# A change to a kernel

A Trainium2 kernel in Tile for eight cores. Each change is traced through the code before it is run; then its result is given, and at the end why.

## The inputs

From the reference program:

~~~python
D_MODEL = 1024
BATCH = 1
SEQ = 1024
DEPTH = 2
HEAD_DIM = 64
N_A_LAYERS = DEPTH // 2
N_B_LAYERS = DEPTH - N_A_LAYERS
MEM_LEN = 256
MEM_HEADS = 4
MEM_W = MEM_HEADS * HEAD_DIM
CONV_W = D_MODEL - MEM_W
CONV_K = 31
NSA_HEADS = (D_MODEL - MEM_W) // HEAD_DIM
NSA_W = NSA_HEADS * HEAD_DIM
NSA_KV_GROUPS = 2
HEADS_PER_GROUP = NSA_HEADS // NSA_KV_GROUPS
CMP_L = 32
CMP_STRIDE = 16
CMP_HID = 256
SEL_L = 64
N_SEL = 16
WIN = 512
Q_BLOCK = 128
D_FF = 4 * D_MODEL
KV_W = 6 * NSA_KV_GROUPS * HEAD_DIM
A_IN_W = 2 * CONV_W + MEM_W
B_IN_W = NSA_W + MEM_W + 3 * NSA_HEADS
kernel_name = 'yoco_conformer_nsa_hybrid'
~~~

The reference program's inputs, by name, type and shape, before any split over the cores:

~~~text
x: bfloat16 [1, 1024, 1024]
mem: bfloat16 [1, 256, 1024]
norm_mix_g: bfloat16 [2, 1024]
norm_mlp_g: bfloat16 [2, 1024]
mem_norm_g: bfloat16 [1024]
w_mem_kv: bfloat16 [2, 1024, 512]
mem_q_norm_g: bfloat16 [2, 64]
mem_k_norm_g: bfloat16 [2, 64]
w_out: bfloat16 [2, 1024, 1024]
w_mlp_in: bfloat16 [2, 1024, 4096]
w_mlp_out: bfloat16 [2, 4096, 1024]
a_w_in: bfloat16 [1, 1024, 1792]
a_b_glu: bfloat16 [1, 1536]
a_dw: bfloat16 [1, 31, 768]
a_dw_b: bfloat16 [1, 768]
a_ln_g: bfloat16 [1, 768]
a_ln_b: bfloat16 [1, 768]
b_w_in: bfloat16 [1, 1024, 1060]
b_gate_b: bfloat16 [1, 36]
b_q_norm_g: bfloat16 [1, 64]
kv_norm_g: bfloat16 [1024]
w_kv: bfloat16 [1024, 768]
k_norm_g: bfloat16 [3, 64]
cmp_pe_k: bfloat16 [32, 64]
cmp_pe_v: bfloat16 [32, 64]
cmp_w1_k: bfloat16 [2048, 256]
cmp_w2_k: bfloat16 [256, 64]
cmp_w1_v: bfloat16 [2048, 256]
cmp_w2_v: bfloat16 [256, 64]
~~~

## The kernel

This version passes the check below. Parts that the changes do not touch are left out, as marked.

~~~python
import numpy as np
import ml_dtypes
from concourse import mybir
import concourse.bass as bass
F32 = mybir.dt.float32
BF = mybir.dt.bfloat16
F16 = mybir.dt.float16
I32 = mybir.dt.int32
AF = mybir.ActivationFunctionType
ALU = mybir.AluOpType
AX = mybir.AxisListType
ALL = [list(range(8))]
NEG = -1.0e30
PAD = -60000.0
def input_shard_spec():
    return {}
def _tables():
    bf = ml_dtypes.bfloat16
    q = np.arange(128)
    causal = np.where(q[None, :] <= q[:, None], 0.0, NEG)
    far = np.where(q[None, :] > q[:, None], 0.0, NEG)
    n = np.arange(64)
    t = np.arange(1024)
    cm = np.where((n[None, :] * 16 + 31 <= t[:, None]) & (n[None, :] < 63), 0.0, NEG)
    cm = cm.reshape(8, 128, 64)
# ... lines 26 to 42 left out
def kernel(tc, ins, outs):
    nc = tc.nc
    V, S, G, T = nc.vector, nc.scalar, nc.gpsimd, nc.tensor
# ... lines 46 to 53 left out
    with es:
        cp = es.enter_context(tc.sbuf_pool(name="cp", bufs=1))
        wk = es.enter_context(tc.sbuf_pool(name="wk", bufs=1))
        pp = es.enter_context(tc.psum_pool(name="pp", bufs=1))
        def big(shape=(128, 2, 512), dt=F32, name="pbig"):
            return pp.tile(list(shape), dt, tag="big", bufs=2, name=name)
        def small(shape=(128, 512), dt=F32, name="psm"):
            return pp.tile(list(shape), dt, tag="sm", bufs=3, name=name)
        def outp(shape=(128, 6, 65), dt=F32, name="po"):
            return pp.tile(list(shape), dt, tag="po", bufs=1, name=name)
        def slot(shape, dt, name):
            return cp.tile(list(shape), dt, tag="r8", bufs=13, name=name)
        def ring(shape, name):
            return slot(shape, BF, name)
        pid = nc.sync.partition_id()
        E = mybir.EngineType
        es.enter_context(tc.manual_schedule(engines={E.PE, E.Activation, E.DVE, E.Pool, E.SP}))
        def drain(*gens):
            for g in gens:
                for _ in g:
                    pass
        def weave(main, side, rate):
            acc = 0.0
            for _ in main:
                acc += rate
                while acc >= 1.0:
                    acc -= 1.0
                    next(side, None)
        x = ins["x"]
        dma = nc.sync.dma_start
        dw_rows = wk.tile([31, 768], BF, tag="q16", name="dw_rows")
        dma(out=dw_rows[:], in_=ins["a_dw"][0, :, :])
        cb = cp.tile([128, 128 * 6], BF, name="cb")
        dma(out=cb[:], in_=d_bf[:, :])
        idb = cb[:, 0:128]
        causT, farT = cb[:, 128:256], cb[:, 256:384]
        caus, far = cb[:, 384:512], cb[:, 512:640]
        onesb = cb[:, 640:768]
        hb = cp.tile([128, 384], F16, name="hb")
        dma(out=hb[:], in_=d_h[:, :])
        id16, ones16, par16 = hb[:, 0:128], hb[:, 128:256], hb[:, 256:384]
        xm = cp.tile([128, 1024], BF, tag="xm", name="xm")
        dma(out=xm[:], in_=x[0, bass.ds(pid * 128, 128), :])
        xh = cp.tile([32, 1024], BF, tag="mixT", name="xh")
        dma(out=xh[:], in_=x[0, bass.ds((pid * 128 + 992) % 1024, 32), :])
        gb = {}
        def load_g(name, ap):
            t = cp.tile([128, 1024], BF, tag="gb", bufs=2, name="g_" + name)
            dma(out=t[:], in_=ap.partition_broadcast(128))
            gb[name] = t
        load_g("mix0", ins["norm_mix_g"][0, :])
        pv_rows = cp.tile([30, 128], BF, name="pv_rows")
# ... lines 106 to 112 left out
        fl = cp.tile([128, 8], F32, name="fl")
        dma(out=fl[:], in_=d_fl[bass.ds(pid, 1), :, :].rearrange("o p f -> (o p) f"))
        dwb = wk.tile([1, 768], BF, tag="ctmp", bufs=1, name="dwb")
        dma(out=dwb[:], in_=ins["a_dw_b"][0:1, :])
        a_w = ins["a_w_in"][0, :, :].rearrange("(k p) n -> p k n", p=128)
        g_rows = cp.tile([34, 128], BF, name="g_rows")
# ... lines 119 to 123 left out
        k_rows = cp.tile([4, 64], BF, name="k_rows")
# ... lines 125 to 128 left out
        awq = cp.tile([128, 8, 256], BF, tag="r4", bufs=3, name="awq")
        dma(out=awq[:], in_=a_w[:, :, 1536:1792])
        memx = cp.tile([128, 2, 1024], BF, tag="r4", bufs=3, name="memx")
        dma(out=memx[:], in_=ins["mem"][0, :, :].rearrange("(a p) d -> p a d", p=128))
        load_g("mem", ins["mem_norm_g"][:])
        gh = cp.tile([128, 2, 64], BF, name="gh")
# ... lines 135 to 137 left out
        def load_wmk(l):
            w = slot([128, 8, 512], BF, f"wmk{l}")
            dma(out=w[:], in_=ins["w_mem_kv"][l, :, :].rearrange("(k p) n -> p k n", p=128))
            wmk.append(w)
        load_wmk(0)
        aw = []
        for i in range(3):
# ... lines 145 to 147 left out
            aw.append(w)
        gate = [None]
        def touch(w):
            if gate[0] is not None:
                G.tensor_copy(w[0:1, 0, 0:1], gate[0])
        def load_wout(l):
            v = ins["w_out"][l, :, :].rearrange("(k p) n -> p k n", p=128)
            us = []
            for i in range(2):
                w = ring([128, 4, 1024], f"wo{l}_{i}")
                if i == 0:
                    touch(w)
                dma(out=w[:], in_=v[:, 4 * i : 4 * i + 4, :])
                us.append(w)
            return us
        def load_mlp(l):
            vi = ins["w_mlp_in"][l, :, :].rearrange("(k p) n -> p k n", p=128)
            vo = ins["w_mlp_out"][l, :, :].rearrange("(f p) n -> p f n", p=128)
            wi, wo = [], []
            for i in range(8):
                w = ring([128, 8, 512], f"wi{l}_{i}")
                dma(out=w[:], in_=vi[:, :, i * 512 : (i + 1) * 512])
                wi.append(w)
            for i in range(8):
                w = ring([128, 16, 256], f"wp{l}_{i}")
                dma(out=w[:], in_=vo[:, (i % 2) * 16 : (i % 2 + 1) * 16, (i // 2) * 256 : (i // 2 + 1) * 256])
                wo.append(w)
            return wi, wo
        wo0 = load_wout(0)
        mlp0 = load_mlp(0)
        mhalf = cp.tile([128, 1], F32, name="mhalf")
        V.memset(mhalf[:], -0.5)
        def rsqrt(dst, src, eps):
            p, n = src.shape
            if n >= 8:
                ve = wk.tile([128, 8], F32, tag="rq_v", name="ve")
                V.tensor_scalar(out=ve[0:p, :], in0=src, scalar1=eps, scalar2=None, op0=ALU.add)
                yi = wk.tile([128, 8], I32, tag="rq_y", name="rq_y")
                t = wk.tile([128, 8], F32, tag="rq_t", name="rq_t")
                V.tensor_scalar(out=yi[0:p, :], in0=ve[0:p, :].bitcast(I32), scalar1=1, scalar2=-1, op0=ALU.logical_shift_right, op1=ALU.bitwise_xor)
                V.tensor_scalar_add_int(yi[0:p, :], yi[0:p, :], 0x5F3759E0)
                y = yi[0:p, :].bitcast(F32)
                for it in range(2):
                    V.tensor_tensor(out=t[0:p, :], in0=y, in1=y, op=ALU.mult)
                    V.scalar_tensor_tensor(out=t[0:p, :], in0=t[0:p, :], scalar=-0.5, in1=ve[0:p, :], op0=ALU.mult, op1=ALU.mult)
                    V.scalar_tensor_tensor(out=(dst if it == 1 else y), in0=t[0:p, :], scalar=1.5, in1=y, op0=ALU.add, op1=ALU.mult)
                return
            ve = wk.tile([128, 16], F32, tag="ve", bufs=2, name="ve")
            V.tensor_scalar(out=ve[0:p, 0:n], in0=src, scalar1=eps, scalar2=None, op0=ALU.add)
            G.tensor_tensor(out=dst, in0=ve[0:p, 0:n], in1=mhalf[0:p, :].to_broadcast([p, n]), op=ALU.pow)
        def sumsq(src, dst):
            p, n = src.shape
            jk = wk.tile([128, 1024], BF, tag="junk", bufs=2, name="jk")
            S.activation(jk[0:p, 0:n], src, AF.Square, scale=0.03125, accum_out=dst)
        def rms_of(ss):
            rs = wk.tile([128, 1], F32, tag="rs", bufs=4, name="rs")
            rsqrt(rs[0 : ss.shape[0], :], ss, 1e-6)
            return rs
        def sum_tile(n=1):
            return wk.tile([128, 4], F32, tag="ss", bufs=4, name="ss")
        def norm_split(src, rs, g):
            h32 = cp.tile([128, 1024], F32, tag="xres", bufs=2, name="h32")
            V.scalar_tensor_tensor(out=h32[:], in0=src, scalar=rs[:, :], in1=g[:, :], op0=ALU.mult, op1=ALU.mult)
            hi = wk.tile([128, 1024], F16, tag="h16", bufs=2, name="hi")
            S.copy(hi[:], h32[:])
            lo = wk.tile([128, 1024], F16, tag="junk", bufs=2, name="lo")
            G.tensor_tensor(out=lo[:], in0=h32[:], in1=hi[:], op=ALU.subtract)
            return hi, lo
        def headnorm(src3, nh, gap, out3, out_lo=None, sq=None):
            fold = len(src3.shape) == 4
            view = (lambda t: t.rearrange("p (a b) d -> p a b d", a=src3.shape[1])) if fold else (lambda t: t)
            if sq is None:
                sq = wk.tile([128, 4, 64], F32, tag="hsq", bufs=2, name="hsq")
            S.activation(view(sq[:, 0:nh, :]), src3, AF.Square, scale=0.125)
            ss = wk.tile([128, 16], F32, tag="hss", bufs=2, name="hss")
            V.tensor_reduce(out=ss[:, 0:nh], in_=sq[:, 0:nh, :], axis=AX.X, op=ALU.add)
            rs = wk.tile([128, 16], F32, tag="hrs", bufs=3, name="hrs")
            rsqrt(rs[:, 0:nh], ss[:, 0:nh], 1e-6)
            yield
            rb = rs[:, 0:nh].unsqueeze(2).to_broadcast([128, nh, 64])
            if gap is None and out_lo is None:
                V.tensor_tensor(out=(out3 if len(out3.shape) == len(src3.shape) else view(out3)), in0=src3, in1=view(rb), op=ALU.mult)
                yield
                return
            tmp = wk.tile([128, 4, 64], F32, tag="htmp", bufs=2, name="htmp")
            V.tensor_tensor(out=tmp[:, 0:nh, :], in0=src3, in1=rb, op=ALU.mult)
            if gap is not None:
                gbc = gap.unsqueeze(1).to_broadcast([128, nh, 64])
                dst = out3 if out_lo is None else tmp[:, 0:nh, :]
                V.tensor_tensor(out=dst, in0=tmp[:, 0:nh, :], in1=gbc, op=ALU.mult)
            if out_lo is not None:
                V.tensor_copy(out3, tmp[:, 0:nh, :])
                V.tensor_tensor(out=out_lo, in0=tmp[:, 0:nh, :], in1=out3, op=ALU.subtract)
            yield
        def normed(xin, rs):
            xn = wk.tile([128, 1024], F16, tag="h16", bufs=2, name="xn")
            V.tensor_scalar(out=xn[:, 0:512], in0=xin[:, 0:512], scalar1=rs[:], scalar2=None, op0=ALU.mult)
            S.activation(xn[:, 512:1024], xin[:, 512:1024], AF.Copy, scale=rs[:])
            pts = []
            for b in range(2):
                pt = small([128, 4, 128], F16, "ptn")
                for k in range(4):
                    T.transpose(pt[:, k, :], xn[:, (4 * b + k) * 128 : (4 * b + k + 1) * 128], id16)
                pts.append(pt)
            return pts
        def with_gain(pts, dst, gc):
            V.tensor_tensor(out=dst[:, 0:4, :], in0=pts[0][:], in1=gc[:, 0:4].unsqueeze(2).to_broadcast([128, 4, 128]), op=ALU.mult)
            for k in range(4):
                S.activation(dst[:, 4 + k, :], pts[1][:, k, :], AF.Copy, scale=gc[:, 4 + k : 5 + k])
        def transpose8(h, p):
            pt = small([128, 8, 128], F16, "ptr")
            for k in range(8):
                T.transpose(pt[:, k, 0:p], h[0:p, k * 128 : (k + 1) * 128], id16[0:p, 0:p])
            return pt
        km0 = cp.tile([128, 4, 256], F16, tag="km", name="km0")
        vm0 = cp.tile([128, 2, 4, 65], F16, tag="vm", name="vm0")
        kd0 = cp.tile([128, 4, 256], F16, tag="km0", name="kd0")
        G.memset(km0[64:128, :, :], 0.0)
        G.memset(km0[64:65, :, :], 1.0)
        G.memset(vm0[:, :, :, 64:65], 1.0)
        dwt = small([128, 6, 32], BF, "dwt")
        for j in range(6):
            T.transpose(dwt[:, j, 0:31], dw_rows[:, j * 128 : (j + 1) * 128], idb[0:31, 0:31])
        dwT = cp.tile([128, 6, 31], F32, name="dwT")
        V.tensor_scalar(out=dwT[:], in0=dwt[:, :, 0:31], scalar1=0.5, scalar2=None, op0=ALU.mult)
        def build(j, eng, n):
            dg = dgs[j]
            for k0 in range(0, 31, n):
                m = min(n, 31 - k0)
                if eng is S:
                    for k in range(k0, k0 + m):
                        S.activation(dg[:, k, :], idb, AF.Copy, scale=dwT[:, j, k : k + 1])
                else:
                    eng.tensor_tensor(
                        out=dg[:, k0 : k0 + m, :],
                        in0=idb.unsqueeze(1).to_broadcast([128, m, 128]),
                        in1=dwT[:, j, k0 : k0 + m].unsqueeze(2).to_broadcast([128, m, 128]),
                        op=ALU.mult,
# ... lines 286 to 298 left out
        h_h = wk.tile([128, 1024], F16, tag="h16", bufs=2, name="h_h")
        V.scalar_tensor_tensor(out=h_h[0:32, :], in0=xh[:], scalar=rs_h[0:32, :], in1=gb["mix0"][0:32, :], op0=ALU.mult, op1=ALU.mult)
        hT = cp.tile([128, 8, 160], F16, tag="hTt", bufs=2, name="hT")
        hTl = cp.tile([128, 8, 128], F16, tag="hTt", bufs=2, name="hTl")
# ... lines 303 to 307 left out
        next(bd[2])
        drain(bd[0])
        pvt = small([128, 256], BF, "pvt")
        T.transpose(pvt[:, 0:30], pv_rows[:, :], idb[0:30, 0:30])
        T.transpose(pvt[:, 32:66], g_rows[0:34, :], idb[0:34, 0:34])
        T.transpose(pvt[0:64, 66:70], k_rows[:, :], idb[0:4, 0:4])
        pv = cp.tile([128, 30], F32, name="pv")
        V.tensor_copy(pv[:], pvt[:, 0:30])
        gT = cp.tile([128, 4, 8], F32, name="gT")
        V.tensor_copy(gT[:].rearrange("p a b -> p (a b)"), pvt[:, 32:64])
        gk = cp.tile([128, 6], F32, name="gk")
        V.tensor_copy(gk[:, 0:2], pvt[:, 64:66])
        V.tensor_copy(gk[0:64, 2:6], pvt[0:64, 66:70])
        V.tensor_scalar(out=gk[:, 0:1], in0=gk[:, 0:1], scalar1=gk[:, 1:2], scalar2=0.125, op0=ALU.mult, op1=ALU.mult)
        for i in (2, 4):
            V.tensor_scalar(out=gk[0:64, i : i + 1], in0=gk[0:64, i : i + 1], scalar1=gk[0:64, i + 1 : i + 2], scalar2=0.125, op0=ALU.mult, op1=ALU.mult)
        bgh = cp.tile([128, 6], F32, name="bgh")
        V.tensor_scalar(out=bgh[:], in0=pv[:, 6:12], scalar1=0.5, scalar2=None, op0=ALU.mult)
        lnp = cp.tile([128, 12], F32, name="lnp")
        V.tensor_scalar(out=lnp[:], in0=pv[:, 18:30], scalar1=0.5, scalar2=None, op0=ALU.mult)
        mixT = cp.tile([128, 8, 128], F16, tag="mixT", name="mixT0")
        gm = cp.tile([128, 1, 64], F32, name="gm")
        V.tensor_tensor(out=gm[:], in0=gh[:, 0:1, :], in1=gh[:, 1:2, :], op=ALU.mult)
        V.tensor_scalar(out=gm[:], in0=gm[:], scalar1=0.125, scalar2=None, op0=ALU.mult)
        vT = cp.tile([128, 6, 160], F16, tag="v2", name="vT")
        pcv = big((128, 2, 512), F32, "pcv")
        pcf = pcv[:].rearrange("p a b -> p (a b)")
        bst = wk.tile([128, 3, 6], F32, tag="bst", name="bst")
        def proj(j):
            ub = small([128, 2, 160], F32, "ub")
            for b in range(2):
                for k in range(8):
                    T.matmul(ub[:, b, :], aw[j // 2][:, k, b, (j % 2) * 128 : (j % 2 + 1) * 128], hT[:, k, :], start=(b == 0 and k == 0), stop=(k == 7), skip_group_check=True)
            ua = wk.tile([128, 160], F16, tag="ua", bufs=2, name="ua")
            S.activation(ua[:], ub[:, 0, :], AF.Identity, bias=pv[:, j : j + 1])
            th = wk.tile([128, 160], F32, tag="th", bufs=2, name="th")
            S.activation(th[:], ub[:, 1, :], AF.Tanh, bias=bgh[:, j : j + 1], scale=0.5)
            V.scalar_tensor_tensor(out=vT[:, j, :], in0=th[:], scalar=1.0, in1=ua[:], op0=ALU.add, op1=ALU.mult)
            V.tensor_scalar(out=vT[:, j, 0:32], in0=vT[:, j, 0:32], scalar1=fl[:, 0:1], scalar2=None, op0=ALU.mult)
        def conv(j):
            for k in range(31):
                T.matmul(pcf[:, j * 128 : (j + 1) * 128], vT[:, j, 2 + k : 130 + k], dgs[j][:, k, :], start=False, stop=(k == 30 and j in (3, 5)), skip_group_check=True)
            if j % 2 == 1:
                V.bn_stats(out=bst[:, j // 2, :], in_=pcf[:, (j - 1) * 128 : (j + 1) * 128])
        memT = cp.tile([128, 8, 256], F16, tag="r4", bufs=3, name="memT")
        memTl = cp.tile([128, 8, 256], F16, tag="r4", bufs=3, name="memTl")
# ... lines 354 to 361 left out
        for i, dst in enumerate((memT, memTl)):
            for a in range(2):
                pt = transpose8(pair[a][i], 128)
                V.tensor_copy(dst[:, 0:4, a * 128 : (a + 1) * 128], pt[:, 0:4, :])
                S.copy(dst[:, 4:8, a * 128 : (a + 1) * 128], pt[:, 4:8, :])
            if i == 0:
                proj(0)
# ... lines 369 to 373 left out
                qm0 = wk.tile([128, 4, 2, 64], F16, tag="qm0", name="qm0")
# ... lines 375 to 380 left out
        wkvB = cp.tile([128, 8, 256], BF, tag="r4", bufs=3, name="wkvB")
        wbs = [slot([128, 8, 512], BF, f"wb{i}") for i in range(2)]
        wbg = cp.tile([128, 8, 36], BF, name="wbg")
# ... lines 384 to 388 left out
        gateb = cp.tile([128, 36], BF, name="gateb")
        dma(out=gateb[:], in_=ins["b_gate_b"][0, :].partition_broadcast(128))
        pc_t = cp.tile([128, 192], BF, name="pc_t")
# ... lines 392 to 394 left out
        for nm_ in ("k", "v"):
# ... lines 396 to 398 left out
            w = cp.tile([128, 2, 64], BF, name="w2" + nm_)
            dma(out=w[:], in_=ins["cmp_w2_" + nm_][:, :].rearrange("(k p) n -> p k n", p=128))
            w2.append(w)
        pe_rows = cp.tile([16, 2, 128], BF, name="pe_rows")
# ... lines 403 to 405 left out
        def mem_kv0():
            pms = []
            for a in range(2):
# ... lines 409 to 415 left out
                kn = wk.tile([128, 4, 3, 64], F16, tag="kn0", bufs=1, name="kn0")
# ... lines 417 to 431 left out
        def mem_kv1(km, vm):
            kn = wk.tile([128, 8, 64], F16, tag="kn", bufs=1, name="kn")
# ... lines 434 to 440 left out
            sq = cp.tile([128, 8, 64], F32, tag="r4", bufs=3, name="hsqm")
# ... lines 442 to 453 left out
        def query_copy(qt, h0, nh):
            qa = wk.tile([128, 6, 128], F16, tag="qa", bufs=2, name="qa")
            G.tensor_copy(qa[:, 0:nh, :], qt[:, h0 : h0 + nh, :])
            return qa
        def with_max(qa, nh, m):
            nm = wk.tile([128, 6], F16, tag="nm", bufs=3, name="nm")
            V.tensor_scalar(out=nm[:, 0:nh], in0=m[:, 0:nh], scalar1=PAD, scalar2=-1.0, op0=ALU.max, op1=ALU.mult)
            per = (nh + 1) // 2
            for b in range(2):
                pr = small([128, 512], F32, "pr")
                for i in range(per):
                    T.matmul(pr[64:65, i * 128 : (i + 1) * 128], nm[:, b * per + i : b * per + i + 1], id16, start=True, stop=True)
                S.copy(qa[64:65, b * per : (b + 1) * per, :].rearrange("p h q -> p (h q)"), pr[64:65, 0 : per * 128])
            return per
        def weighted(nh, qa, per, tiles, k_of, v_of, mask_of, np_, done, out=outp):
            po = out()
            pts = []
            def scores(kt):
                st = big((128, 2, 512), F32, "st")
                mk = mask_of(kt)
                for b in range(2):
                    o = st[0:np_, b, 0 : per * 128]
                    k_of(kt, b, o, qa, mk is None)
                    if mk is not None:
                        T.matmul(o, idb[0:np_, 0:np_], mk.unsqueeze(1).to_broadcast([np_, per, 128]), start=False, stop=True)
                pt = wk.tile([128, 2, 384], F16, tag="pt", bufs=3, name="pt")
                S.activation(pt[0:np_, :, 0 : per * 128], st[0:np_, :, 0 : per * 128], AF.Exp)
                pts.append(pt)
            def values(kt):
                for h in range(nh):
                    T.matmul(
                        po[:, h, :],
                        pts[kt][0:np_, h // per, (h % per) * 128 : (h % per + 1) * 128],
                        v_of(kt, h),
                        start=(kt == 0 and h == 0),
                        stop=(kt == tiles - 1),
                        skip_group_check=True,
                    )
# ... lines 492 to 501 left out
        def recip_sum(po, nh):
            rc = wk.tile([128, 6], F32, tag="rc", bufs=3, name="rc")
            V.tensor_scalar(out=rc[:, 0:nh], in0=po[:, 0:nh, 64], scalar1=1e-30, scalar2=None, op0=ALU.max)
            V.reciprocal(out=rc[:, 0:nh], in_=rc[:, 0:nh])
            return rc
        def mem_attention(l, qts, out3):
            pairs = list(zip(Kmem[l], qts))
            last = len(pairs) - 1
            m = wk.tile([128, 6], F32, tag="m6", bufs=3, name="m6")
# ... lines 511 to 521 left out
            def k_of(kt, b, o, qa, stop):
                for h in range(2):
                    for i, (kt_, q) in enumerate(pairs):
                        T.matmul(o[:, h * 128 : (h + 1) * 128], kt_[:, 2 * b + h, kt * 128 : (kt + 1) * 128], q[:, 2 * b + h, :], start=(i == 0), stop=(i == last))
            def done(po):
                rc = recip_sum(po, 4)
                V.tensor_tensor(out=out3, in0=po[:, 0:4, 0:64], in1=rc[:, 0:4].unsqueeze(2).to_broadcast([128, 4, 64]), op=ALU.mult)
            yield from weighted(4, qa, per, 2, k_of, lambda kt, h: Vmem[l][:, kt, h, :], lambda kt: None, 128, done)
        def mem_branch0():
# ... lines 531 to 533 left out
            qt0 = cp.tile([128, 4, 128], F16, name="qt0")
            V.tensor_copy(qt0[:], pqt[:])
            qth = cp.tile([128, 4, 128], F16, tag="qtm", name="qth")
# ... lines 537 to 540 left out
            mo = wk.tile([128, 4, 64], F16, tag="kk", name="mo")
# ... lines 542 to 563 left out
        for b, (c0, c1) in enumerate(((0, 512), (512, 768))):
# ... lines 565 to 588 left out
        mv_ = wk.tile([128, 2], F32, tag="mv", name="mv_")
        V.bn_aggr(out=mv_[:], in_=bst[:].rearrange("p a b -> p (a b)"))
        rl = wk.tile([128, 1], F32, tag="rl", name="rl")
        rsqrt(rl[:], mv_[:, 1:2], 1e-5)
        nb = wk.tile([128, 1], F32, tag="nb", name="nb")
        V.scalar_tensor_tensor(out=nb[:], in0=mv_[:, 0:1], scalar=-1.0, in1=rl[:], op0=ALU.mult, op1=ALU.mult)
        yn = wk.tile([128, 768], F16, tag="h16", bufs=2, name="yn")
        V.tensor_scalar(out=yn[:, 0:512], in0=pcf[:, 0:512], scalar1=mv_[:, 0:1], scalar2=rl[:], op0=ALU.subtract, op1=ALU.mult)
        S.activation(yn[:, 512:768], pcf[:, 512:768], AF.Identity, bias=nb[:], scale=rl[:])
        yy = wk.tile([128, 6, 128], F16, tag="yy", bufs=1, name="yy")
        ty = wk.tile([128, 6, 128], F16, tag="ty", bufs=1, name="ty")
# ... lines 600 to 604 left out
        for j in range(3):
            V.tensor_scalar(out=yy[:, j, :], in0=pyt[0][:, j, :], scalar1=lnp[:, j : j + 1], scalar2=lnp[:, 6 + j : 7 + j], op0=ALU.mult, op1=ALU.add)
        for j in range(3, 6):
            S.activation(yy[:, j, :], pyt[1][:, j - 3, :], AF.Identity, bias=lnp[:, 6 + j : 7 + j], scale=lnp[:, j : j + 1])
        for i in range(2):
            sl = slice(3 * i, 3 * i + 3)
            S.activation(ty[:, sl, :], yy[:, sl, :], AF.Tanh)
            V.scalar_tensor_tensor(out=mixT[:, sl, :], in0=ty[:, sl, :], scalar=1.0, in1=yy[:, sl, :], op0=ALU.add, op1=ALU.mult)
        def out_proj(wo, xin, xo, early, late):
            ss = sum_tile()
            px = big((128, 2, 512), F32, "px")
            def mm(b, k, first, last):
                mT, kk_ = k
                T.matmul(px[:, b, :], mT, wo[kk_ // 4][:, kk_ % 4, b * 512 : (b + 1) * 512], start=first, stop=last)
# ... lines 619 to 622 left out
            for b in range(2):
                for n, k in enumerate(late):
                    mm(b, k, False, n == len(late) - 1)
                cs = slice(b * 512, (b + 1) * 512)
                V.tensor_tensor(out=xo[:, cs], in0=px[:, b, :], in1=xin[:, cs], op=ALU.add)
                sumsq(xo[:, cs], ss[:, b : b + 1])
            V.tensor_tensor(out=ss[:, 0:1], in0=ss[:, 0:1], in1=ss[:, 1:2], op=ALU.add)
            yield rms_of(ss[:, 0:1])
        x1 = cp.tile([128, 1024], F32, tag="xres", bufs=2, name="x1")
# ... lines 632 to 634 left out
        def mlp(l, xin, rs, g, wi, wo, finish, between, chunks):
            hm = cp.tile([128, 8, 128], F16, tag="hTt", bufs=2, name="hm")
            with_gain(normed(xin, rs), hm, g)
            hid = cp.tile([128, 32, 128], F16, tag="hk", name=f"hid{l}")
            for u in range(8):
# ... lines 640 to 643 left out
                r_ = wk.tile([128, 4, 128], F16, tag="relu", bufs=2, name="relu")
                S.activation(r_[:], ph[:], AF.Relu)
                V.tensor_tensor(out=hid[:, 4 * u : 4 * u + 4, :], in0=r_[:], in1=r_[:], op=ALU.mult)
            between()
            for c, (c0, c1) in enumerate(chunks):
                px = small([128, 256], F32, "pmo")
                q = c0 // 256
                for f in range(32):
                    T.matmul(px[:, 0 : c1 - c0], hid[:, f, :], wo[2 * q + f // 16][:, f % 16, c0 - q * 256 : c1 - q * 256], start=(f == 0), stop=(f == 31))
                finish(c, slice(c0, c1), px[:, 0 : c1 - c0])
        x2 = cp.tile([128, 1024], F32, tag="xres", bufs=2, name="x2")
        s2_ = sum_tile()
        def fin0(c, cs, px):
            V.tensor_tensor(out=x2[:, cs], in0=px, in1=x1[:, cs], op=ALU.add)
            sumsq(x2[:, cs], s2_[:, c : c + 1])
        qtm1 = cp.tile([128, 4, 128], F16, tag="qtm", name="qtm1")
        qt1 = cp.tile([128, 12, 128], F16, tag="qt1", name="qt1")
        Kg = slot([128, 15, 256], F16, "Kg")
        Vg = slot([128, 15, 256], F16, "Vg")
        Vs = cp.tile([128, 8, 2, 65], F16, tag="v2", name="Vs")
        Vw = cp.tile([128, 5, 2, 65], F16, name="Vw")
        Vc = cp.tile([64, 2, 65], F16, name="Vc")
        Kc = cp.tile([128, 2, 64], F16, name="Kc")
        km1 = cp.tile([128, 4, 256], F16, tag="km", name="km1")
        vm1 = cp.tile([128, 2, 4, 65], F16, tag="vm", name="vm1")
# ... lines 669 to 681 left out
        def between0():
            fills()
            for t in (Kg, Vg):
                G.memset(t[:, 0:7, :], 0.0)
        mlp(0, x1[:], rs_1, gT[:, 0, :], mlp0[0], mlp0[1], fin0, between0, [(256 * c, 256 * c + 256) for c in range(4)])
        mk1 = mem_kv1(km1, vm1)
        next(mk1)
        Ka = cp.tile([128, 4, 1024], F16, tag="hk", name="Ka")
        for i in range(4):
            dma(out=Ka[64:128, i, :], in_=d_kr[bass.ds(pid, 1), :, :].rearrange("o p f -> (o p) f"))
        s2s = sum_tile()
        V.tensor_reduce(out=s2s[:, 0:1], in_=s2_[:], axis=AX.X, op=ALU.add)
        rs_x = rms_of(s2s[:, 0:1])
        hkT = cp.tile([128, 8, 128], F16, tag="hTt", bufs=2, name="hkT")
        hqT = cp.tile([128, 8, 128], F16, tag="hTt", bufs=2, name="hqT")
        pts = normed(x2[:], rs_x)
        next(mk1)
        with_gain(pts, hkT, gT[:, 2, :])
        with_gain(pts, hqT, gT[:, 3, :])
        Cg = cp.tile([128, 8, 256], F16, tag="r4", bufs=3, name="Cg")
        with tc.collective(replica_groups=ALL, shared_outs=[Kg[:, 7:15, :], Cg[:], Vg[:, 7:15, :]], sems=3) as cc:
            pkv = small([128, 512], F32, "pkv")
            for k in range(8):
                T.matmul(pkv[:], hkT[:, k, :], wkvA[:, k, :], start=(k == 0), stop=(k == 7))
            kk = wk.tile([128, 2, 2, 64], F16, tag="kk", name="kk")
            hn = headnorm(pkv[:].rearrange("p (a b d) -> p a b d", a=2, d=64)[:, :, 0:2, :], 4, None, kk[:].rearrange("p g a d -> p a g d"))
            next(hn)
            vsend = wk.tile([128, 256], F16, tag="vsend", bufs=3, name="vsend")
            S.copy(vsend[:].rearrange("p (a d) -> p a d", a=2), pkv[:].rearrange("p (a b d) -> p a b d", a=2, b=2)[:, :, 1, :])
            pu = [outp([128, 512], F32, "pu0")]
            for k in range(8):
                T.matmul(pu[0][:], hqT[:, k, :], wbs[0][:, k, :], start=(k == 0), stop=(k == 7))
            pkc_ = small([128, 256], F32, "pkc_")
            for k in range(8):
                T.matmul(pkc_[:], hkT[:, k, :], wkvB[:, k, :], start=(k == 0), stop=(k == 7))
            drain(hn)
            csend0 = wk.tile([128, 256], F16, tag="vsend", bufs=3, name="csend0")
            S.copy(csend0[:], pkc_[:])
            q16 = wk.tile([128, 16, 64], F16, tag="q16", name="q16")
            hsq = cp.tile([128, 2, 8, 64], F32, tag="r4", bufs=3, name="hsq8")
            def q_norm(b, c0, n):
                return headnorm(pu[b][:, c0 : c0 + n * 64].rearrange("p (h d) -> p h d", d=64), n, None, q16[:, 8 * b + c0 // 64 : 8 * b + c0 // 64 + n, :], None, hsq[:, b, :, :])
            q0 = q_norm(0, 0, 8)
            next(q0)
            pk = small([128, 2, 128], F16, "pk1")
            for g in range(2):
                T.transpose(pk[:, g, :], kk[:, g, :, :].rearrange("p a d -> p (a d)"), id16)
            ksend = wk.tile([128, 2, 128], F16, tag="ksend", name="ksend")
            V.tensor_scalar(out=ksend[:], in0=pk[:], scalar1=gk[:, 0:1], scalar2=None, op0=ALU.mult)
            pcs = small([128, 4, 64], F32, "pcs")
            for i in range(4):
                for p in range(2):
                    T.matmul(pcs[64 * p : 64 * p + 64, i, :], csend0[:, i * 64 : (i + 1) * 64], par16[:, p * 64 : (p + 1) * 64], start=True, stop=True)
            csend = wk.tile([128, 4, 64], F16, tag="vsend", bufs=3, name="csend")
            V.tensor_copy(csend[:], pcs[:])
            for (dst, src), r in zip(
                ((Kg[:, 7:15, :], ksend[:].rearrange("p i t -> p (i t)")), (Cg[:], csend[:].rearrange("p i t -> p (i t)")), (Vg[:, 7:15, :], vsend[:])),
                cc.sems,
            ):
                inc = cc.remote_dma_broadcast_einops(dst, src, remote_sem=r, repeat="R p f -> S p R f")
                cc.wait_inc(r, inc, acquire=[dst])
        gate[0] = Vg[0:1, 7, 0:1]
        pu.append(small([128, 512], F32, "pu1"))
        for k in range(8):
            T.matmul(pu[1][:], hqT[:, k, :], wbs[1][:, k, :], start=(k == 0), stop=(k == 7))
        drain(q0)
        def q_t(c0):
            n = 4 if c0 == 12 else 6
            pt = small([128, 8, 128], F16, "pqt")
            for h in range(n):
                T.transpose(pt[0:64, h, :], q16[:, c0 + h, :], id16)
            if c0 == 12:
                S.copy(qtm1[0:64, :, :], pt[0:64, 0:4, :])
            elif c0 == 0:
                V.tensor_copy(qt1[0:64, 0:3, :], pt[0:64, 0:3, :])
                S.copy(qt1[0:64, 3:6, :], pt[0:64, 3:6, :])
            else:
                S.copy(qt1[0:64, 6:12, :], pt[0:64, 0:6, :])
        q_t(0)
        gates = cp.tile([128, 12, 3], F32, name="gates")
        def other_queries():
            g = q_norm(1, 0, 8)
            next(g)
            yield
            pg = small([128, 36], F32, "pg")
            for k in range(8):
                T.matmul(pg[:], hqT[:, k, :], wbg[:, k, :], start=(k == 0), stop=(k == 7))
            drain(g)
            gf = gates[:].rearrange("p h b -> p (h b)")
            V.tensor_tensor(out=gf, in0=pg[:], in1=gateb[:], op=ALU.add)
            yield
            q_t(6)
            yield
            q_t(12)
            S.activation(gf, gf, AF.Tanh, scale=0.5)
            V.tensor_scalar(out=gf, in0=gf, scalar1=1.0, scalar2=0.5, op0=ALU.add, op1=ALU.mult)
            yield
        mix1 = cp.tile([128, 1024], F16, tag="xm", name="mix1")
        dv = V.partition_id()
        def key_window(i):
            a, g = divmod(i, 2)
            V.tensor_copy(Ka[0:64, i, :].rearrange("p (r t) -> p r t", t=128), Kg[64 * a : 64 * a + 64, bass.ds(dv, 8), g * 128 : (g + 1) * 128])
        def value_window(dst, c0, off, n):
            for g in range(2):
                V.tensor_copy(dst[:, :, g, 0:64], Vg[:, bass.ds(dv + off, n), c0 + g * 64 : c0 + (g + 1) * 64])
        acc = cp.tile([128, 12, 64], F32, tag="c3", name="acc")
        def gated_sums(src, n, g, br):
            rc = recip_sum(src, n)
            if br is not None:
                V.tensor_tensor(out=rc[:, 0:n], in0=rc[:, 0:n], in1=gates[:, g * 6 : g * 6 + 6, br], op=ALU.mult)
            return rc[:, 0:n].unsqueeze(2).to_broadcast([128, n, 64])
        def combine(po, n, g, br, first, out=None):
            ps = cp.tile([128, 6, 65], F32, tag="r4", bufs=3, name="posb")
            S.copy(ps[:, 0:n, :], po[:, 0:n, :])
            bc = gated_sums(ps, n, g, br)
            dst = acc[:, g * 6 : g * 6 + 6, :] if out is None else out
            if first or out is not None:
                G.tensor_tensor(out=dst, in0=ps[:, 0:n, 0:64], in1=bc, op=ALU.mult)
            else:
                tmp = wk.tile([128, 6, 64], F32, tag="ctmp", bufs=1, name="ctmp")
                G.tensor_tensor(out=tmp[:], in0=ps[:, 0:n, 0:64], in1=bc, op=ALU.mult)
                G.tensor_tensor(out=dst, in0=dst, in1=tmp[:], op=ALU.add)
        def combine_last(po, g, br):
            bc = gated_sums(po, 6, g, br)
            tmp = wk.tile([128, 6, 64], F32, tag="ctmp", bufs=1, name="ctmp")
            V.tensor_tensor(out=tmp[:], in0=po[:, :, 0:64], in1=bc, op=ALU.mult)
            V.tensor_tensor(out=mix1[:, g * 384 : g * 384 + 384].rearrange("p (h d) -> p h d", d=64), in0=acc[:, g * 6 : g * 6 + 6, :], in1=tmp[:], op=ALU.add)
        class Stage:
            ready = False
            def prepare(self):
                if self.qa_tag == "qa":
                    self.qa = wk.tile([128, 6, 128], F16, tag="qa", bufs=2, name="qa")
                else:
                    self.qa = cp.tile([128, 6, 128], F16, tag=self.qa_tag, bufs=2, name="qa")
                G.tensor_copy(self.qa[:, 0 : self.nh, :], self.qt[:, self.h0 : self.h0 + self.nh, :])
            def shift(self):
                nh, per = self.nh, self.nh // 2
                if self.m2 is not None:
                    self.m = wk.tile([128, 6], F32, tag="m6", bufs=3, name="m6")
                    V.tensor_reduce(out=self.m[:], in_=self.m2[:], axis=AX.X, op=ALU.max)
                nm = wk.tile([128, 6], F16, tag="nm", bufs=3, name="nm")
                V.tensor_scalar(out=nm[:, 0:nh], in0=self.m[:, 0:nh], scalar1=PAD, scalar2=-1.0, op0=ALU.max, op1=ALU.mult)
                yield
                for b in range(2):
                    pr = small([128, 512], F32, "pr")
                    for i in range(per):
                        T.matmul(pr[64:65, i * 128 : (i + 1) * 128], nm[:, b * per + i : b * per + i + 1], id16, start=True, stop=True)
                    (V.tensor_copy if b == 1 and self is slc0 else S.copy)(self.qa[64:65, b * per : (b + 1) * per, :].rearrange("p h q -> p (h q)"), pr[64:65, 0 : per * 128])
                self.ready = True
                yield
            def scores(self, kt):
                per, np_ = self.nh // 2, self.np_
                st = big((128, 2, 512), F32, "st")
                mk = self.mask_of(kt)
                for b in range(2):
                    o = st[0:np_, b, 0 : per * 128]
                    self.keys(kt, b, o, mk is None)
                    if mk is not None:
                        T.matmul(o, idb[0:np_, 0:np_], mk.unsqueeze(1).to_broadcast([np_, per, 128]), start=False, stop=True)
                self.pt = pt = wk.tile([128, 2, 384], F16, tag="pt", bufs=3, name="pt")
                S.activation(pt[0:np_, :, 0 : per * 128], st[0:np_, :, 0 : per * 128], AF.Exp)
                return pt
            def values(self, kt, pt):
                per = self.nh // 2
                if kt == 0:
                    self.po = outp()
                for h in range(self.nh):
                    T.matmul(
# ... lines 850 to 853 left out
                        stop=(kt == self.tiles - 1),
                        skip_group_check=True,
                    )
                if kt == self.tiles - 1:
                    self.finish(self.po)
        class Branch(Stage):
            nh, np_, qt = 6, 128, qt1
            def __init__(self, g, nk, koff, kidx, mask, v_of, mask_of, finish, qa_tag):
                self.__dict__.update(locals())
                self.h0, self.tiles = g * 6, nk // 128
                self.m2 = wk.tile([128, 6, 2], F32, tag="m12", bufs=3, name="m2")
            def maxima(self):
                half = self.nk // 2
                for h in range(6):
                    for i in range(2):
                        o = i * half
                        pf = small([128, 512], F32, "ps1")
                        ms_ = [(c - o, mk) for c, mk in self.mask if o <= c < o + half]
                        T.matmul(pf[:, 0:half], qt1[:, self.h0 + h, :], Ka[:, self.kidx, self.koff + o : self.koff + o + half], start=True, stop=not ms_, skip_group_check=True)
                        for i_, (c, mk) in enumerate(ms_):
                            T.matmul(pf[:, c : c + 128], idb, mk, start=False, stop=(i_ + 1 == len(ms_)), skip_group_check=True)
                        V.tensor_reduce(out=self.m2[:, h, i : i + 1], in_=pf[:, 0:half], axis=AX.X, op=ALU.max)
                        yield
            def keys(self, kt, b, o, stop):
                T.matmul(o, Ka[:, self.kidx, self.koff + kt * 128 : self.koff + (kt + 1) * 128], self.qa[:, b * 3 : b * 3 + 3, :], start=True, stop=stop)
        class Compressed(Stage):
            nh, np_, tiles, qt, m2 = 6, 64, 1, qt1, None
            def __init__(self, g, finish, qa_tag):
                self.__dict__.update(locals())
                self.h0 = g * 6
            def maxima(self):
                self.m = wk.tile([128, 6], F32, tag="m6", bufs=3, name="m6")
                ps = small([128, 6, 64], F32, "psc")
                T.matmul(ps[:], idb, pc_t[:, 0:64].unsqueeze(1).to_broadcast([128, 6, 64]), start=True, stop=False, skip_group_check=True)
                for h in range(6):
                    T.matmul(ps[:, h, :], qt1[:, self.h0 + h, :], Kc[:, self.g, :], start=False, stop=(h == 5), skip_group_check=True)
                V.tensor_reduce(out=self.m[:], in_=ps[:], axis=AX.X, op=ALU.max)
                yield
            def mask_of(self, kt):
                return pc_t[0:64, 64:192]
            def v_of(self, kt, h):
                return Vc[:, self.g, :]
            def keys(self, kt, b, o, stop):
                T.matmul(o, Kc[:, self.g, :], self.qa[:, b * 3 : b * 3 + 3, :], start=True, stop=stop)
        class Memory(Stage):
            nh, np_, tiles, qt, h0, m2 = 4, 128, 2, qtm1, 0, None
            def __init__(self, finish, qa_tag):
                self.__dict__.update(locals())
            def maxima(self):
                self.m = wk.tile([128, 6], F32, tag="m6", bufs=3, name="m6")
                for b in range(2):
                    pm = small([128, 2, 256], F32, "pms")
                    for h in range(2):
                        T.matmul(pm[:, h, :], qtm1[:, 2 * b + h, :], km1[:, 2 * b + h, :], start=True, stop=True)
                    V.tensor_reduce(out=self.m[:, 2 * b : 2 * b + 2], in_=pm[:], axis=AX.X, op=ALU.max)
                    yield
            def mask_of(self, kt):
                return None
            def v_of(self, kt, h):
                return vm1[:, kt, h, :]
            def keys(self, kt, b, o, stop):
                for h in range(2):
                    T.matmul(o[:, h * 128 : (h + 1) * 128], km1[:, 2 * b + h, kt * 128 : (kt + 1) * 128], self.qa[:, 2 * b + h, :], start=True, stop=True)
        def branch_end(n, g, br, first, out=None):
            return lambda po: combine(po, n, g, br, first, out)
        def slc_stage(g, tag):
            return Branch(g, 1024, 0, g, ((896, caus),), lambda kt, h: Vs[:, kt, g, :], lambda kt: causT if kt == 7 else None, branch_end(6, g, 1, g == 0), tag)
        def win_stage(g, finish, tag):
            return Branch(g, 640, 384, 2 + g, ((0, far), (512, caus)), lambda kt, h: Vw[:, kt, g, :], lambda kt: {0: farT, 4: causT}.get(kt), finish, tag)
        slc0, slc1 = slc_stage(0, "qa"), slc_stage(1, "hTt")
        win0, win1 = win_stage(0, branch_end(6, 0, 2, False), "gb"), win_stage(1, lambda po: combine_last(po, 1, 2), "qa")
        mem1 = Memory(branch_end(4, 0, None, True, mix1[:, 768:1024].rearrange("p (h d) -> p h d", h=4)), "qa")
        cmp0, cmp1 = Compressed(0, branch_end(6, 0, 0, False), "gb"), Compressed(1, branch_end(6, 1, 0, True), "hTt")
        def compress():
            ppe = small([128, 2, 16], BF, "ppe")
            for i in range(2):
                T.transpose(ppe[:, i, :], pe_rows[:, i, :], idb[0:16, 0:16])
            peT = cp.tile([128, 2, 16], BF, name="peT")
            S.copy(peT[:], ppe[:])
            hb_c = cp.tile([128, 4], F32, name="hb_c")
            phb = small([128, 4], F32, "phb")
            for it in range(4):
                for lp in range(16):
                    T.matmul(phb[:, it : it + 1], w1[it // 2][:, lp, (it % 2) * 128 : (it % 2 + 1) * 128], peT[:, it // 2, lp : lp + 1], start=(lp == 0), stop=(lp == 15), skip_group_check=True)
            S.copy(hb_c[:], phb[:])
            C2 = cp.tile([128, 4, 520], F16, tag="r4", bufs=3, name="C2")
            G.memset(C2[:, :, 512:520], 0.0)
            yield
            for i in range(4):
                (V.tensor_copy if i < 2 else S.copy)(C2[:, i, 0:512].rearrange("p (r t) -> p r t", t=64), Cg[:, :, i * 64 : (i + 1) * 64])
            yield
            uu2 = cp.tile([128, 2, 4, 128], F32, tag="r4", bufs=3, name="uu2")
            uu, u2 = uu2[:, 0, :, :], uu2[:, 1, :, :]
            ge = wk.tile([128, 4, 128], F16, tag="relu", bufs=2, name="ge")
            pkc = [None]
            def hidden(i):
                for t in range(2):
                    it = i * 2 + t
                    ph = small([128, 128], F32, "phid")
                    for lp in range(16):
                        w = w1[i][:, lp, t * 128 : (t + 1) * 128]
                        T.matmul(ph[:, 0:128], w, C2[:, 2 * i : 2 * i + 2, lp : lp + 505 : 8], start=(lp == 0), stop=(lp == 15), skip_group_check=True)
                        if lp % 4 == 3:
                            yield
                    S.activation(uu[:, it, :], ph[:, 0:128], AF.Identity, bias=hb_c[:, it : it + 1])
                    S.activation(u2[:, it, :], uu[:, it, :], AF.Square)
            def gelu(i):
                sl = slice(2 * i, 2 * i + 2)
                V.scalar_tensor_tensor(out=u2[:, sl, :], in0=u2[:, sl, :], scalar=1.0 / 0.044715, in1=uu[:, sl, :], op0=ALU.add, op1=ALU.mult)
                yield
                S.activation(u2[:, sl, :], u2[:, sl, :], AF.Tanh, scale=0.7978845608028654 * 0.044715)
                yield
                V.scalar_tensor_tensor(out=ge[:, sl, :], in0=u2[:, sl, :], scalar=1.0, in1=uu[:, sl, :], op0=ALU.add, op1=ALU.mult)
                yield
            def keys_end():
# ... lines 969 to 972 left out
                kc_raw = wk.tile([128, 1, 64], F32, tag="kc_raw", name="kc_raw")
                V.tensor_scalar(out=kc_raw[:, 0, :], in0=pkc[:], scalar1=0.5, scalar2=None, op0=ALU.mult)
                kc16 = wk.tile([128, 1, 64], F16, tag="kc16", name="kc16")
                hn = headnorm(kc_raw[:], 1, None, kc16[:])
                next(hn)
                yield
                drain(hn)
                yield
                pkt = small([128, 128], F16, "pkt")
# ... lines 982 to 984 left out
            def values_end():
                yield from gelu(1)
                pvc = small([64, 2, 64], F32, "pvc")
                for g in range(2):
                    for t in range(2):
                        T.matmul(pvc[:, g, :], ge[:, 2 + t, g * 64 : (g + 1) * 64], w2[1][:, t, :], start=(t == 0), stop=(t == 1))
                S.activation(Vc[:, :, 0:64], pvc[:], AF.Copy, scale=0.5)
                yield
# ... lines 993 to 1001 left out
            yield from ve_
        def mixed(a, b, n=1):
            for _ in a:
                for _ in range(n):
                    next(b, None)
                yield
        def chain(*gens):
            for g in gens:
                yield from g
        cm = compress()
        oq = other_queries()
        next(cm)
        key_window(0)
        slc0.prepare()
        wo1 = load_wout(1)
        mlp1 = load_mlp(1)
        mk_cm = chain(mk1, cm)
        pre = chain(oq, mixed(mk1, cm), cm)
        drain(mixed(slc0.maxima(), pre, 2))
        drain(slc0.shift())
        def call(f, *a):
            f(*a)
            yield
        key_window(2)
        value_window(Vs, 0, 0, 8)
        win0.prepare()
        mem1.prepare()
        early = chain(pre, mem1.maxima(), mem1.shift())
        small_ones = chain(call(cmp0.prepare), call(cmp1.prepare), cmp0.maxima(), cmp1.maxima(), cmp0.shift(), cmp1.shift())
        side = chain(
            mixed(win0.maxima(), early),
            early,
            call(value_window, Vw, 128, 3, 5),
            win0.shift(),
            call(key_window, 1),
            mixed(slc1.maxima(), small_ones),
            small_ones,
            call(slc1.prepare),
# ... lines 1040 to 1048 left out
        for n, (st, kt) in enumerate(seq):
# ... lines 1050 to 1056 left out
            if n >= 2:
                seq[n - 2][0].values(seq[n - 2][1], pts[n - 2])
        drain(side)
        mixT1 = cp.tile([128, 8, 128], F16, tag="mixT", name="mixT1")
        x3 = cp.tile([128, 1024], F32, tag="xres", bufs=2, name="x3")
        def transposed(ks):
            pt = small([128, 8, 128], F16, "ptr")
            for i, k in enumerate(ks):
                T.transpose(pt[:, i, :], mix1[:, k * 128 : (k + 1) * 128], id16)
            return pt
        S.copy(mix1[:, 0:384], acc[:, 0:6, :].rearrange("p h d -> p (h d)"))
        pt = transposed((0, 1, 2, 6, 7))
# ... lines 1069 to 1080 left out
        def between1():
            for i in range(2):
                fins.append(slot([128, 2, 8, 256], BF, f"fin{i}"))
            views = []
            for c0, c1 in chunks:
                q = c0 // 256
                views.append(fins[q // 2][:, q % 2, :, c0 - q * 256 : c1 - q * 256])
            cc1.append(views)
            cc1.append(es.enter_context(tc.collective(replica_groups=ALL, shared_outs=[f[:] for f in fins], sems=len(chunks))))
        def fin1(c, cs, px):
            views, cc = cc1
            ob = wk.tile([128, 256], BF, tag="vsend", bufs=3, name="ob")
            ob = ob[:, 0 : cs.stop - cs.start]
            V.tensor_tensor(out=ob, in0=px, in1=x3[:, cs], op=ALU.add)
            inc = cc.remote_dma_broadcast_einops(views[c], ob, remote_sem=cc.sems[c], repeat="R p f -> S p R f")
            cc.wait_inc(cc.sems[c], inc, acquire=[views[c]])
            dma(out=out_v[:, :, cs], in_=views[c])
        mlp(1, x3[:], rs_3, gT[:, 1, :], mlp1[0], mlp1[1], fin1, between1, chunks)
~~~

## The check

Each version is built for the chip and then run in the instruction-level simulator with its race detector on. The run must end, and the outputs must be finite and agree with the reference within bounds. A version can fail by a data race, a semaphore race, a deadlock, NaN or inf, wrong values, a read of memory that it has not written, or a refusal by the build. The simulator fills memory that was never written with NaN and refuses most reads of bytes that still belong to an earlier tile. Tile gives a tile its slot at its first write; tiles of one tag take their slots in the order in which the code first writes them, while other ready work may be reordered; a deadlock over slots is found when the kernel is built.

## Change 1, to the kernel above

~~~diff
--- before.py
+++ after.py
@@ -179,19 +179,6 @@
         V.memset(mhalf[:], -0.5)
         def rsqrt(dst, src, eps):
             p, n = src.shape
-            if n >= 8:
-                ve = wk.tile([128, 8], F32, tag="rq_v", name="ve")
-                V.tensor_scalar(out=ve[0:p, :], in0=src, scalar1=eps, scalar2=None, op0=ALU.add)
-                yi = wk.tile([128, 8], I32, tag="rq_y", name="rq_y")
-                t = wk.tile([128, 8], F32, tag="rq_t", name="rq_t")
-                V.tensor_scalar(out=yi[0:p, :], in0=ve[0:p, :].bitcast(I32), scalar1=1, scalar2=-1, op0=ALU.logical_shift_right, op1=ALU.bitwise_xor)
-                V.tensor_scalar_add_int(yi[0:p, :], yi[0:p, :], 0x5F3759E0)
-                y = yi[0:p, :].bitcast(F32)
-                for it in range(2):
-                    V.tensor_tensor(out=t[0:p, :], in0=y, in1=y, op=ALU.mult)
-                    V.scalar_tensor_tensor(out=t[0:p, :], in0=t[0:p, :], scalar=-0.5, in1=ve[0:p, :], op0=ALU.mult, op1=ALU.mult)
-                    V.scalar_tensor_tensor(out=(dst if it == 1 else y), in0=t[0:p, :], scalar=1.5, in1=y, op0=ALU.add, op1=ALU.mult)
-                return
             ve = wk.tile([128, 16], F32, tag="ve", bufs=2, name="ve")
             V.tensor_scalar(out=ve[0:p, 0:n], in0=src, scalar1=eps, scalar2=None, op0=ALU.add)
             G.tensor_tensor(out=dst, in0=ve[0:p, 0:n], in1=mhalf[0:p, :].to_broadcast([p, n]), op=ALU.pow)
@@ -259,6 +246,10 @@
             for k in range(8):
                 T.transpose(pt[:, k, 0:p], h[0:p, k * 128 : (k + 1) * 128], id16[0:p, 0:p])
             return pt
+        def warm(n):
+            pw = big((128, 2, 512), F32, "pw")
+            for _ in range(n):
+                T.matmul(pw[:, 0, :], idb, cb[:, 0:512], start=True, stop=True, skip_group_check=True)
         km0 = cp.tile([128, 4, 256], F16, tag="km", name="km0")
         vm0 = cp.tile([128, 2, 4, 65], F16, tag="vm", name="vm0")
         kd0 = cp.tile([128, 4, 256], F16, tag="km0", name="kd0")
@@ -698,6 +689,7 @@
         next(mk1)
         with_gain(pts, hkT, gT[:, 2, :])
         with_gain(pts, hqT, gT[:, 3, :])
+        next(mk1)
         Cg = cp.tile([128, 8, 256], F16, tag="r4", bufs=3, name="Cg")
         with tc.collective(replica_groups=ALL, shared_outs=[Kg[:, 7:15, :], Cg[:], Vg[:, 7:15, :]], sems=3) as cc:
             pkv = small([128, 512], F32, "pkv")
@@ -719,10 +711,6 @@
             S.copy(csend0[:], pkc_[:])
             q16 = wk.tile([128, 16, 64], F16, tag="q16", name="q16")
             hsq = cp.tile([128, 2, 8, 64], F32, tag="r4", bufs=3, name="hsq8")
-            def q_norm(b, c0, n):
-                return headnorm(pu[b][:, c0 : c0 + n * 64].rearrange("p (h d) -> p h d", d=64), n, None, q16[:, 8 * b + c0 // 64 : 8 * b + c0 // 64 + n, :], None, hsq[:, b, :, :])
-            q0 = q_norm(0, 0, 8)
-            next(q0)
             pk = small([128, 2, 128], F16, "pk1")
             for g in range(2):
                 T.transpose(pk[:, g, :], kk[:, g, :, :].rearrange("p a d -> p (a d)"), id16)
@@ -741,10 +729,19 @@
                 inc = cc.remote_dma_broadcast_einops(dst, src, remote_sem=r, repeat="R p f -> S p R f")
                 cc.wait_inc(r, inc, acquire=[dst])
         gate[0] = Vg[0:1, 7, 0:1]
+        def q_norm(b, c0, n):
+            return headnorm(pu[b][:, c0 : c0 + n * 64].rearrange("p (h d) -> p h d", d=64), n, None, q16[:, 8 * b + c0 // 64 : 8 * b + c0 // 64 + n, :], None, hsq[:, b, :, :])
+        q0 = q_norm(0, 0, 6)
+        next(q0)
+        next(mk1)
         pu.append(small([128, 512], F32, "pu1"))
         for k in range(8):
             T.matmul(pu[1][:], hqT[:, k, :], wbs[1][:, k, :], start=(k == 0), stop=(k == 7))
+        gate[0] = Cg[0:1, 0, 0:1]
         drain(q0)
+        q1 = [q_norm(0, 384, 2), q_norm(1, 0, 8)]
+        for g in q1:
+            next(g)
         def q_t(c0):
             n = 4 if c0 == 12 else 6
             pt = small([128, 8, 128], F16, "pqt")
@@ -757,16 +754,15 @@
                 S.copy(qt1[0:64, 3:6, :], pt[0:64, 3:6, :])
             else:
                 S.copy(qt1[0:64, 6:12, :], pt[0:64, 0:6, :])
+        warm(4)
         q_t(0)
+        warm(4)
         gates = cp.tile([128, 12, 3], F32, name="gates")
         def other_queries():
-            g = q_norm(1, 0, 8)
-            next(g)
-            yield
             pg = small([128, 36], F32, "pg")
             for k in range(8):
                 T.matmul(pg[:], hqT[:, k, :], wbg[:, k, :], start=(k == 0), stop=(k == 7))
-            drain(g)
+            drain(*q1)
             gf = gates[:].rearrange("p h b -> p (h b)")
             V.tensor_tensor(out=gf, in0=pg[:], in1=gateb[:], op=ALU.add)
             yield
@@ -1015,8 +1011,11 @@
         slc0.prepare()
         wo1 = load_wout(1)
         mlp1 = load_mlp(1)
-        mk_cm = chain(mk1, cm)
-        pre = chain(oq, mixed(mk1, cm), cm)
+        def take(g, n):
+            for _ in range(n):
+                next(g, None)
+                yield
+        pre = chain(take(cm, 3), oq, cm, mk1)
         drain(mixed(slc0.maxima(), pre, 2))
         drain(slc0.shift())
         def call(f, *a):
~~~

### Trace

1. Hunks in diff order.
   - `rsqrt` loses its `n >= 8` Vector branch (tags `rq_v`, `rq_y`, `rq_t`), so every width takes `ve` and the Pool `pow`.
   - `warm(n)` is new: tag `big`, matmuls of `idb` with `cb[:, 0:512]`.
   - A third `next(mk1)` comes before `Cg`.
   - `q_norm` and `q0` leave the collective block. `q0` covers 6 heads, and a fourth `next(mk1)` follows it.
   - `gate[0]` becomes `Cg[0:1, 0, 0:1]`. `q1` holds two generators (2 and 8 heads), each advanced once.
   - `warm(4)` surrounds `q_t(0)`. `other_queries` drops its own norm and its first yield.
   - `pre` becomes `chain(take(cm, 3), oq, cm, mk1)`.

2. `rsqrt` with n = 8: `ve` is [128, 16] and `ve[0:p, 0:n]` is written on Vector. `G.tensor_tensor(out=dst, in0=ve..., in1=mhalf...to_broadcast([p, n]), op=ALU.pow)` then reads it. Every operand is in SBUF, so Pool's lack of PSUM access is not touched. `mhalf` is memset before any call. `dst` is `rs[:, 0:nh]` from a [128, 16] tile. Legal and in range for n = 2, 4, 6, 8.

3. Are all heads of `q16` written before `q_t` reads them? `q0 = q_norm(0, 0, 6)` writes heads 0..5. `q_norm(0, 384, 2)` starts at 384 // 64 = 6 and writes 6..7; `q_norm(1, 0, 8)` writes 8..15. `q_t(0)` reads 0..5 after `drain(q0)`. `q_t(6)` reads 6..11 and `q_t(12)` reads 12..15, both after `drain(*q1)` in the first step of `oq`. All 16 heads are covered.

4. Does the scratch in `hsq` clash? `q0` fills `hsq[:, 0, 0:6, :]` and reduces it in the same step. `q1[0]` rewrites `hsq[:, 0, 0:2, :]` after that reduce, an ordinary write-after-read that Tile orders; `q1[1]` uses `hsq[:, 1]`. The `hrs` tag has 3 slots: `q1[0]` and `q1[1]` hold two at once, and a norm of `mk1`, if still open, makes three. The shared `hss` is finished with inside each step, so its 2 slots suffice.

5. Can tag `r4` (3 slots) lock? Earlier holders are `memT`, `memTl`, `wkvB`. In the old code `Cg`, `hsq8` and `C2` were all first written before the third `next(mk1)`. The scratch `hsqm` may now be written at step three, ahead of `Cg`, or at step four, after `hsq8`.
   - Step three: `hsqm` and `Cg` take the two memory slots, and `hsq8` takes that of `hsqm` or `wkvB` once `pkc_` is computed, which precedes it on the tensor queue.
   - Step four: `Cg`, `hsq8`, `hsqm` fill three slots with `wkvB` already dead.
   - `C2` then takes the slot of `hsqm` or `wkvB`, both read out by then; the reader of `hsqm` is the `tensor_reduce` in the same headnorm step. `uu2` takes that of `hsq8` or `Cg`, read out by then.
   
   The exact step is among the left-out lines of `mem_kv1`; neither placement printed above closes a cycle.

6. Can tag `sm` (3 slots) lock now that `q1` keeps `pu1` open? `pu1` is live until the multiply in `drain(*q1)`. `pqt`, `ppe` and `phb` come and go, each freed by a copy. Trip 1 of `mixed(slc0.maxima(), pre, 2)`: `ps1` is written and reduced, `take` step 1 copies `Cg` into `C2`, and on the printed body step 2 opens `phid` with four matmuls. Trip 2: another `ps1`, reduced; step 3 adds four matmuls; `pg` follows. At that point `pu1`, `phid`, `pg` are live, exactly three, because the second `ps1` was reduced earlier on Vector. `drain(*q1)` and the gate add then free `pu1` and `pg` without waiting on any later matmul, and trip 3 finds slots.

7. Would strict rotation of slots break that count? The old code kept `pu1` open across `pqt`, `ppe`, `phb` and the first `ps1`, four later tiles of a 3-slot tag, and its release on Vector came after the reduce of that `ps1`. A strict rotation would have locked there, so slots are taken as they come free. A fourth holder would need `mk1` to keep a `sm` tile after its fourth step; the lines of `mem_kv1` that would tell are left out, and nothing printed shows one.

8. `warm`: `idb` is [128, 128] and `cb[:, 0:512]` 512 columns, both BF from one loaded tile of 768 columns. Output `pw[:, 0, :]` is 512 fp32, one bank. Each matmul has `start=True`, so nothing stale is added, and no line reads `pw`. Four writes to one bank come from one engine; the Trainium skill's TensorE page states that matmuls start and complete in program order. Tag `big` has 2 slots. A tile without a reader is released by its matmuls, so the next `big` tile waits only for the tensor queue.

9. Is `Cg` valid where `touch` reads it? `cc.wait_inc(r, inc, acquire=[dst])` covers `Cg[:]`. `load_wout(1)` runs after `next(cm)`, `key_window(0)` and `slc0.prepare()`, but before `pre` advances, so `Cg` has not yet been copied out or released: `uu2` cannot be written until later steps of `cm`. The Pool read is one SBUF element into `w[0:1, 0, 0:1]`, which the DMA then overwrites in tracked order. The gate now follows a different receive, with no bytes at risk.

10. `pu[0]` sits in `po` (1 slot) and is now read until `drain(*q1)`. The next `outp()` is in `values`, at `kt == 0`, after the `slc0` maxima and shift; the read comes earlier in program order. `hqT` in `hTt` is still read by `pg`, before `slc1` or `cmp1` prepares a tile of that tag.

11. Does the new `pre` deliver everything in time? Twelve maxima give 24 steps: 3 of `cm`, 4 of `oq`, then `cm`. `qtm1` and `qt1` heads 6..11 are written by about step 7, before `mem1.prepare()`. `early` finishes `pre`, including `mk1`, before `mem1.maxima()` reads `km1`. `cmp0.maxima()` comes after `early`, so `Kc` and `Vc` exist. `take` uses `next(g, None)` and leaves `cm` open for the later chain. `mk_cm` has no printed reader.

12. Weighing: no wrong index, unwritten byte or unordered access appears. The riskiest new access is `pu1` held beside `phid` and `pg` in three PSUM slots. `drain(*q1)` closes it, freeing `pu1` with no later matmul needed. The residual risk is a slot deadlock through hidden holders in `mem_kv1`. The forecast is a pass.

Verdict before the run: it passes the check (chance of passing: 77 in 100).

### Result

The version passed the check.

## Why change 1 passed

A near version deadlocked:

~~~text
concourse.bass_interp.DeadlockException: Deadlock detected!
Tile pw_1681 (needed by I-1682, InstMatmult from kernel.py::252) is waiting for a slot of tag 'po' of pool 'pp' (bufs=1); all of that tag's slots are held by pu0_1604.
If the tiles on a line above must be live at the same time, raise bufs= for their tag or give some of them another tag.
Core 0, ins I-1683, InstMatmult from kernel.py::252 deadlocked waiting for instruction I-1682, InstMatmult from kernel.py::252 to start in instruction I-1683
Core 0, ins I-1684, InstMatmult from kernel.py::252 deadlocked waiting for instruction I-1683, InstMatmult from kernel.py::252 to start in instruction I-1684
[cut]
~~~

From that version to this one:

~~~diff
--- before.py
+++ after.py
@@ -248,7 +248,7 @@
             return pt
         def warm(n):
-            pw = outp([128, 512], F32, "pw")
+            pw = big((128, 2, 512), F32, "pw")
             for _ in range(n):
-                T.matmul(pw[:], idb, cb[:, 0:512], start=True, stop=True, skip_group_check=True)
+                T.matmul(pw[:, 0, :], idb, cb[:, 0:512], start=True, stop=True, skip_group_check=True)
         km0 = cp.tile([128, 4, 256], F16, tag="km", name="km0")
         vm0 = cp.tile([128, 2, 4, 65], F16, tag="vm", name="vm0")
~~~

The weakest place is the scratch tile of `warm`. `warm(4)` runs on both sides of `q_t(0)`, while `pu0` still has a reader to come: `q_norm(0, 384, 2)` has only been advanced once, and its multiply from `pu[0]` is emitted by `drain(*q1)` in `other_queries`. `pu0` holds tag `po`, which has `bufs=1`.

In the near version `pw` came from `outp`, so it needed that one slot. The message says so: `pw_1681` waits for tag `po`, held by `pu0_1604`. The likely cycle, which the cut message does not print in full, runs as follows. The warm matmul waits for `pu0`'s last read on Vector. That read stands behind the Vector copy in `q_t(0)`. That copy needs transposes which stand on the tensor queue behind the warm matmul.

`pw = big((128, 2, 512), F32, "pw")` removes that wait. `big` has two slots. Its printed users before this point, `pcv`, the first `px` and the `st` tiles of `weighted`, have been read out by then, and the `st` tiles of `Stage.scores` come later. `pw` has no reader, so nothing after its matmuls delays its release. The deciding rule, from the code and the message, is that a tile cannot take the only slot of a tag while a read of the holder depends on the waiting instruction.

On a chip. No chip run of this version is shown, and a pass in the simulator leaves that open.

The trace in hindsight. Steps 8 and 10 together hold the deciding facts: `pw` uses `big`, and `pu[0]` keeps the one `po` slot until `drain(*q1)`. The trace never joins them, and step 8 does not check who held `big` before. Step 12 puts the main risk on `pu1` in `sm` instead.

Step 11 is false at "4 of `oq`". The new `other_queries` has three yields, so `qt1` heads 6..11 are written at step 5 of `pre` and `qtm1` at step 6. Its "by about step 7" is loose but holds, and the conclusion stands.

Step 5 is false where `pkc_` precedes `hsq8` "on the tensor queue". The first write of `hsq8` is the `S.activation` in `headnorm`, on the Scalar engine. The code writes it after `S.copy(csend0[:], pkc_[:])`, so the order that the step needs still holds.

Steps 5, 6 and 7 rest partly on left-out lines of `mem_kv1` and `compress`. The pass settles their doubts about slot deadlocks in `r4` and `sm` for this build.

To carry over. When an edit adds a scratch PSUM tile between two reads of a long-lived one, check whether its tag has a free slot there, and whether the holder's last read is queued behind work that needs the new tile.
